# A change to a kernel

A Trainium2 kernel in raw Bass. Each change is traced through the code before it is run; then its result is given, and at the end why.

## The inputs

From the reference program:

~~~python
D_MODEL = 1024
BATCH = 1
SEQ = 1024
DEPTH = 1
BLOCK = 128
FOX_HEADS = 8
FOX_HD = 64
SWA_HEADS = 8
SWA_KV = 2
SWA_HD = 64
WINDOW = 128
POOL_WINDOWS = (2, 4, 8, 16)
POOL_GROUPS = 4
POOL_GW = 128
POOL_W = POOL_GROUPS * POOL_GW
CONV_W = 512
CONV_K = 31
N_BRANCH = 4
PEER_HEADS = 8
PEER_DQ = 256
N_KEYS = 128
N_EXPERTS = N_KEYS * N_KEYS
PEER_TOPK = 16
PEER_CHUNK = 128
LN_EPS = 1e-5
ALPHA = (2 * DEPTH) ** 0.25
BETA = (8 * DEPTH) ** -0.25
IN_SIZES = (FOX_HEADS * FOX_HD, FOX_HEADS * FOX_HD, FOX_HEADS * FOX_HD, FOX_HEADS,
            SWA_HEADS * SWA_HD, SWA_KV * SWA_HD, SWA_KV * SWA_HD,
            POOL_W, 2 * CONV_W, N_BRANCH * D_MODEL)
D_IN = 3 * FOX_HEADS * FOX_HD + FOX_HEADS + SWA_HEADS * SWA_HD + 2 * SWA_KV * SWA_HD + POOL_W + 2 * CONV_W + N_BRANCH * D_MODEL
kernel_name = "fox_pool_conv_swa_peer_deepnorm_hybrid"
_drawn_inputs = setup_inputs
def setup_inputs(seed: int = 0) -> dict:
    key = jax.random.key(seed)
    ks = jax.random.split(key, 32)
    n = lambda k, shape: jax.random.normal(k, shape, jnp.float32)
    L, D = DEPTH, D_MODEL
    return {
        "x": n(ks[0], (BATCH, SEQ, D)),
        "w_in": n(ks[1], (L, D, D_IN)) * D ** -0.5,
        "b_f": 3.0 + 0.5 * n(ks[2], (L, FOX_HEADS)),
        "swa_sinks": 0.5 * n(ks[3], (L, SWA_HEADS)),
        "pool_w": n(ks[4], (L, POOL_GROUPS, POOL_GW, POOL_GW)) * POOL_GW ** -0.5,
        "pool_scale": 1.0 + 0.1 * n(ks[5], (L, POOL_W)),
        "dw_w": n(ks[6], (L, CONV_K, CONV_W)) * CONV_K ** -0.5,
        "dw_b": 0.02 * n(ks[7], (L, CONV_W)),
        "conv_ln_g": 1.0 + 0.1 * n(ks[8], (L, CONV_W)),
        "conv_ln_b": 0.02 * n(ks[9], (L, CONV_W)),
        "p_fox": n(ks[10], (L, FOX_HEADS * FOX_HD, D)) * (FOX_HEADS * FOX_HD) ** -0.5 * BETA,
        "p_swa": n(ks[11], (L, SWA_HEADS * SWA_HD, D)) * (SWA_HEADS * SWA_HD) ** -0.5 * BETA,
        "p_pool": n(ks[12], (L, POOL_W, D)) * POOL_W ** -0.5 * BETA,
        "p_conv": n(ks[13], (L, CONV_W, D)) * CONV_W ** -0.5 * BETA,
        "w_out": n(ks[14], (L, D, D)) * D ** -0.5 * BETA,
        "ln1_g": 1.0 + 0.1 * n(ks[15], (L, D)),
        "ln1_b": 0.02 * n(ks[16], (L, D)),
        "peer_wq": n(ks[17], (L, D, PEER_HEADS * PEER_DQ)) * D ** -0.5,
        "peer_k1": n(ks[18], (L, N_KEYS, PEER_DQ // 2)) * (PEER_DQ // 2) ** -0.5,
        "peer_k2": n(ks[19], (L, N_KEYS, PEER_DQ // 2)) * (PEER_DQ // 2) ** -0.5,
        "peer_u": n(ks[20], (L, N_EXPERTS, D)) * D ** -0.5,
        "peer_v": n(ks[21], (L, N_EXPERTS, D)) * BETA,
        "ln2_g": 1.0 + 0.1 * n(ks[22], (L, D)),
        "ln2_b": 0.02 * n(ks[23], (L, D)),
    }
def setup_inputs(seed=0):
    import zlib
    import numpy as np
    out = dict(_drawn_inputs(seed))
    spreads = {}
    factors = {'swa_sinks': 3.414, 'dw_b': 3.362, 'conv_ln_b': 4.731, 'ln2_b': 2.923}
    for name, (base, spread) in spreads.items():
        noise = np.random.default_rng([zlib.crc32(name.encode()), seed]).standard_normal(out[name].shape)
        drawn = base * np.exp(spread * noise) if base else spread * noise
        out[name] = __import__('jax').numpy.asarray(drawn.astype(out[name].dtype))
    for name, factor in factors.items():
        out[name] = (out[name] * factor).astype(out[name].dtype)
    return out
~~~

## The kernel

This version passes the check below. Parts that the changes do not touch are left out, as marked.

~~~python
from contextlib import ExitStack
import concourse.bass as bass
from concourse import mybir
import numpy as np
ALU = mybir.AluOpType
ACT = mybir.ActivationFunctionType
AX = mybir.AxisListType
F32 = mybir.dt.float32
F16 = mybir.dt.float16
BF16 = mybir.dt.bfloat16
U32 = mybir.dt.uint32
P = 128
D = 1024
T = 1024
KD = D // P
NCH = T // P
H = 8
# ... lines 18 to 20 left out
TOPK = 16
NKEY = 128
NSEL = H * TOPK
NEXP = NKEY * NKEY
ND = NCH // 2
DT = ND * P
NU = 2
NV = 8
# ... lines 29 to 31 left out
ALPHA = 2.0 ** 0.25
WS = 256.0
# ... lines 34 to 52 left out
def project(nc, ctx, M, A):
    sem = lambda n: ctx.enter_context(nc.semaphore(n))
    Tt, xh, xl, hc, cacc, wf, wh, wl, pa, pb, sq, rs = (
        M[n] for n in "T xh xl hc cacc wf wh wl pa pb sq rs".split())
    ps = M["ps"]
    cv = M["chan"]
    yT_pool, yT_conv = M["yT_pool"], M["yT_conv"]
    w_in = [sem("w_in0"), sem("w_in1")]
# ... lines 61 to 69 left out
        sem(n) for n in "mean_mm centred squared sq_used conv_std normed silu".split())
# ... lines 71 to 81 left out
        for dst, src in M["const_loads"]:
# ... lines 83 to 89 left out
    def _(act):
        def split(b, s):
            act.wait_ge(w_in[s], b * 8 + (16 - 8 * s))
            act.activation(wh[s][:], wf[s][:], ACT.Copy, scale=WS)
            act.activation(wf[s][:], wf[s][:], ACT.Copy, scale=WS).then_inc(w_scaled, 1)
# ... lines 95 to 129 left out
        for b in range(24, B_ALL):
# ... lines 131 to 147 left out
            if b == 28:
# ... lines 149 to 152 left out
                for g in range(4):
                    act.wait_ge(silu, g + 1)
                    act.activation(yT_conv[:, g, :, 0, :], cacc[:, g, :].rearrange("p (a b) -> p a b", a=NCH),
                                   ACT.Copy).then_inc(conv_hi, 1)
# ... lines 157 to 173 left out
    def _(pe):
        def unit(s, half, by_token, first=False):
# ... lines 176 to 190 left out
        def block_of(b, s, by_token, first=False):
            pe.wait_ge(w_ready, b + 1)
            for half in range(2):
                if not first:
                    pe.wait_ge(evac, 2 * b + (half - 3))
                unit(s, half, by_token, first)
# ... lines 197 to 233 left out
        for half in range(2):
# ... lines 235 to 240 left out
    def _(dve):
# ... lines 242 to 249 left out
        for g in range(4):
            dve.wait_ge(sig, g + 1)
            nc.vector.tensor_tensor(hc[:, g, CK - 1:], Tt[:, S_CA + g, :], Tt[:, S_CG + g, :],
                                    ALU.mult).then_inc(h_done, 1)
        dve.wait_ge(h_done, 4)
        dve.wait_ge(c_in, 16 * len(M["const_loads"]))
        with dve.Fori(0, 2) as q:
            for k in range(CK):
                for r in range(2):
# ... lines 259 to 265 left out
                    else:
                        dve.wait_ge(tap, q * (2 * CK) + (2 * k + r - 1))
                        nc.vector.scalar_tensor_tensor(acc, src, w, acc, ALU.mult, ALU.add).then_inc(tap, 1)
        dve.wait_ge(evac, 2 * 12)
        n = 0
        for g in range(4):
# ... lines 272 to 274 left out
            for s in range(g + 1):
                src, dst = bufs[s % 2], bufs[(s + 1) % 2]
                dve.wait_ge(d_pool, n)
                nc.vector.tensor_tensor(dst[:, 16:], src[:, 16:], src[:, 16 - 2 ** s:16 + T - 2 ** s],
                                        ALU.add).then_inc(d_pool, 1)
# ... lines 280 to 282 left out
            nc.vector.tensor_tensor(M["p16"][:], R[:, 16:32], M["rc"][:, g, :], ALU.mult).then_inc(d_pool, 1)
# ... lines 284 to 298 left out
        for g in range(4):
            nc.vector.tensor_tensor(cacc[:, g, :], cacc[:, g, :], rs[:], ALU.mult).then_inc(normed, 1)
# ... lines 301 to 304 left out
        for g in range(4):
            dve.wait_ge(pool_hi, g + 1)
            nc.vector.scalar_tensor_tensor(
                yT_pool[:, g, :, 1, :], ps[:, 4 + 2 * (g % 2):6 + 2 * (g % 2), :].rearrange("p a (b c) -> p (a b) c", b=4),
                cv[:, 3, g:g + 1], yT_pool[:, g, :, 0, :], ALU.mult, ALU.subtract).then_inc(pool_lo, 1)
def attention(nc, ctx, M, A):
    sem = lambda n: ctx.enter_context(nc.semaphore(n))
    Tt, ps = M["T"], M["ps"]
# ... lines 313 to 338 left out
    f_abs, f_exp, f_ln, f_z, f_c = (sem(n) for n in "f_abs f_exp f_ln f_sig f_cum".split())
    cb_mm, cb_done = sem("decay_mm"), sem("decay_copied")
    s_done, s_read, p_done = sem("scores"), sem("scores_read"), sem("probs")
# ... lines 342 to 345 left out
    ws_done, ws_max, ws_exp, ws_den, ws_pv, ws_y = (
        sem(n) for n in "swa_scores swa_max swa_exp swa_den swa_pv swa_y".split())
# ... lines 348 to 351 left out
    def copied(ins, g):
        ins.then_inc(t_copied[g % 2], 1)
# ... lines 354 to 356 left out
    def _(act):
# ... lines 358 to 363 left out
        def copy_group(g):
            kind = groups[g][0]
            bank = ps[:, 4 + g % 2, :]
# ... lines 367 to 374 left out
            elif kind == "y":
                _, j, q = groups[g]
                act.activation(yT_fox[:, j, q, 0, :], bank[:, 0:P], ACT.Copy).then_inc(y_hi, 1)
# ... lines 378 to 384 left out
            else:
                _, n = groups[g]
                act.activation(yT_swa[:, :, n, 0, :], bank.rearrange("p (a b) -> p a b", a=4),
                               ACT.Copy).then_inc(y_hi, 1)
        for i in range(2 * H):
            act.wait_ge(cb_mm, i + 1)
            act.activation(cb[:, i // 2, 512 * (i % 2):512 * (i % 2) + 512], ps[:, 6 + i % 2, :],
                           ACT.Copy).then_inc(cb_done, 1)
        for u in range(NU + 3):
            if u < NU:
                W = (units[u][1] + 1) * P
                act.wait_ge(s_read, u + 1)
                act.activation(sb[u % 3][:, 0:W], sb[u % 3][:, 0:W], ACT.Exp, scale=-1.0,
                               bias=nb[:, u % 4:u % 4 + 1], accum_out=rsum[:, u % 4:u % 4 + 1]).then_inc(p_done, 1)
# ... lines 399 to 403 left out
        def swa_exps(n):
            k0 = P if n == 0 else 0
# ... lines 406 to 423 left out
    def _(pe):
        def scores(u):
# ... lines 426 to 439 left out
        def turn(g):
            group_free(pe, g)
            kind = groups[g][0]
            bank = ps[:, 4 + g % 2, :]
# ... lines 444 to 460 left out
        def values(u):
            j, q, r = units[u]
            for g in fox_groups[u]:
                pe.wait_ge(t_copied[g % 2], g // 2 + 1)
            if u >= 2:
                pe.wait_ge(y_done, u - 1)
            for b in range(q + 1):
                m = pe.matmul(ps[:, 6 + u % 2, 0:HD], pt[u % 2][:, b, :],
                              Tt[:, S_VF + j, b * P + r * HD:b * P + r * HD + HD], start=b == 0, stop=b == q)
            m.then_inc(pv, 1)
# ... lines 471 to 478 left out
        for u in range(NU + 2):
            if u + 1 < NU:
                scores(u + 1)
            if u < NU:
                pe.wait_ge(p_done, u + 1)
# ... lines 484 to 490 left out
        def swa_scores(n):
            k0 = P if n == 0 else 0
# ... lines 493 to 529 left out
    def _(dve):
# ... lines 531 to 540 left out
        nc.vector.tensor_tensor_scan(ft[:], M["ones_t"][:], fz[:], 0.0, ALU.mult, ALU.add).then_inc(f_z, 1)
        dve.wait_ge(f_z, 3)
        nc.vector.tensor_scalar(M["negc"][:], ft[:], -1.0 / SC, None, ALU.mult).then_inc(f_c, 1)
        def copy_group(g):
            kind = groups[g][0]
            bank = ps[:, 4 + g % 2, :]
# ... lines 547 to 554 left out
            elif kind == "y":
                _, j, q = groups[g]
                dve.wait_ge(y_hi, j * NCH + q + 1)
# ... lines 558 to 566 left out
            else:
                _, n = groups[g]
                dve.wait_ge(y_hi, 4 * NCH + n + 1)
                copied(nc.vector.tensor_tensor(yT_swa[:, :, n, 1, :], bank.rearrange("p (a b) -> p a b", a=4),
                                               yT_swa[:, :, n, 0, :], ALU.subtract), g)
        def finish(u):
            j, q, r = units[u]
            dve.wait_ge(p_done, u + 1)
# ... lines 575 to 578 left out
            nc.vector.tensor_scalar(Tt[:, S_QF + j, c:c + HD], ps[:, 6 + u % 2, 0:HD],
                                    rsum[:, u % 4:u % 4 + 1], None, ALU.mult).then_inc(y_done, 1)
        dve.wait_ge(cb_done, 2 * H)
        for u in range(NU + 3):
            if u < NU:
# ... lines 584 to 589 left out
                nc.vector.tensor_tensor_reduce(
                    sb[u % 3][:, 0:W], ps[:, b0:b0 + 2, :].rearrange("p a b -> p (a b)")[:, 0:W],
                    cb[:, 2 * j + r, 0:W], -SC, 3e38, ALU.add, ALU.min, nb[:, u % 4:u % 4 + 1]).then_inc(s_read, 1)
# ... lines 593 to 599 left out
        def swa_max(n):
            k0 = P if n == 0 else 0
# ... lines 602 to 609 left out
            nc.vector.tensor_scalar(M["wnb"][:], M["wnb"][:], -1.0, None, ALU.mult).then_inc(ws_max, 1)
        def swa_finish(n):
            dve.wait_ge(ws_pv, n + 1)
            for r in range(2):
                ins = nc.vector.tensor_tensor(
# ... lines 615 to 618 left out
            ins.then_inc(ws_y, 1)
# ... lines 620 to 638 left out
def merge(nc, ctx, M, A):
    sem = lambda n: ctx.enter_context(nc.semaphore(n))
    Tt, ps, xh, xl, sf, sh, sl, sg, tmp = (M[n] for n in "T ps xh xl sf sh sl sg tmp".split())
# ... lines 642 to 646 left out
    gate_mm, y_mm, gate, product = sem("gate_mm"), sem("y_mm"), sem("gate"), sem("product")
# ... lines 648 to 664 left out
    def _(act):
        def split(i, s):
            act.wait_ge(s_in[s], 8 * i + (16 - 8 * s))
            act.activation(sh[s][:], sf[s][:], ACT.Copy, scale=WS)
            act.activation(sf[s][:], sf[s][:], ACT.Copy, scale=WS).then_inc(scaled, 1)
# ... lines 670 to 715 left out
    def _(dve):
        nc.vector.memset(tmp[0][:], 0.0).then_inc(free, 4)
        for t in range(3):
            dve.wait_ge(first_high, t + 1)
            third = slice(4 * t, 4 * t + 4)
            ins = nc.vector.scalar_tensor_tensor(sl[0][:, third, :], sf[0][:, third, :], WS, sh[0][:, third, :],
                                                 ALU.mult, ALU.subtract)
        ins.then_inc(ready, 1)
        with dve.Fori(0, NQ) as cq:
            for b in range(NB):
                for c in range(NCH):
# ... lines 727 to 730 left out
                    if b == 0:
                        nc.vector.scalar_tensor_tensor(out, ps[:, 4 + c % 4, 0:CW], RWS, sg[c % 4][:],
                                                       ALU.mult, ALU.mult).then_inc(free, 1)
                    else:
                        nc.vector.scalar_tensor_tensor(tmp[c % 2][:], ps[:, 4 + c % 4, 0:CW], RWS, sg[c % 4][:],
                                                       ALU.mult, ALU.mult).then_inc(free, 1)
                        dve.wait_ge(free, i + 5)
                        nc.vector.tensor_tensor(out, out, tmp[c % 2][:], ALU.add)
SEQ = [("m", 0), ("m", 1), ("m", 2), ("x", 0), ("m", 3), ("x", 1), ("m", 4), ("x", 2), ("m", 5), ("x", 3),
       ("m", 6), ("x", 4), ("m", 7), ("x", 5), ("x", 6), ("x", 7)]
M_STEP = {c: i for i, (kind, c) in enumerate(SEQ) if kind == "m"}
X_STEP = {c: i for i, (kind, c) in enumerate(SEQ) if kind == "x"}
# ... lines 743 to 762 stand in the diff
    for n in range(NROW):
        if n == 64:
            last[5], last[6] = 48, 49
        s = min(last, key=lambda k: (last[k], k))
        prev.append(last[s])
        last[s] = n
        count[s] += 1
        slot.append(s)
# ... lines 771 to 834 stand in the diff
    Tt, ps, ident = M["T"], M["ps"], M["ident"]
# ... lines 836 to 844 stand in the diff
    sc = sco[:].rearrange("p (b n) -> p b n", n=NKEY)
    oh = sco[:].rearrange("p (e a) -> p e a", a=16)
    wo = Tt[:, S_WO:S_WO + 8, :].bitcast(F16).rearrange("p k (h c) -> p k h c", h=2)
    wof = [Tt[:, S_WOF + i, :] for i in range(2)]
    wqt = [Tt[:, 10 + i, :] for i in range(2)]
    xin = [Tt[:, 8 + i, :] for i in range(2)]
    x1t = Tt[:, 0:4, :].rearrange("p a (b t) -> p (a b) t", b=2)
    ut = [Tt[:, 4 + i, :].rearrange("p (k e) -> p k e", k=KD) for i in range(NUT)]
# ... lines 853 to 859 stand in the diff
    x1 = [Tt[:, S_X1 + c, :] for c in range(NCH)]
    kt, iota, cand, v16, ix, top, pos, posf = (
        M[n] for n in "kt iota cand v16 ix top pos posf".split())
    idx, gg, hid, pick, pt, gh16 = (M[n] for n in "idx_all gg_all hid_all pick pick_t gh16".split())
# ... lines 864 to 869 left out
    ln_in, keys_in = sem("ln_in"), sem("keys_in")
    wo_high, wo_ready = sem("wo_high"), sem("wo_ready")
    fold_mm, fold_hi, fold_lo = sem("fold_mm"), sem("fold_hi"), sem("fold_lo")
    turned, t_hi, t_lo, mix, summed, normed = (sem(n) for n in "turned t_hi t_lo mix_mm summed normed".split())
    s_mm, s_out, s_stored, x1_stored = (sem(n) for n in "s_mm s_out s_stored x1_stored".split())
    sc_in, sc_free, exp_in, exp_out = (sem(n) for n in "sc_in sc_free exp_in exp_out".split())
# ... lines 876 to 879 left out
    dense_mm, dense_out = sem("dense_turned"), sem("dense_x1t")
    u_in = [sem(f"u_in{i}") for i in range(NUT)]
    h_mm, h_out = sem("h_mm"), sem("h_out")
# ... lines 883 to 894 stand in the diff
        return x1[c]
    @block.sync
    def _(sp):
# ... lines 898 to 903 left out
        sp.dma_start(ln[:], A["ln"][:, 0:2]).then_inc(ln_in, 16)
        sp.dma_start(iota[:], A["iota"]).then_inc(ln_in, 16)
# ... lines 906 to 911 left out
        for i, (kind, c) in enumerate(SEQ):
            if kind == "m":
# ... lines 914 to 916 left out
                if c % 2:
                    sp.wait_ge(normed, c + 1)
                    sp.dma_start(A["x1"][c // 2], x1[c]).then_inc(x1_stored, 16)
            else:
                sp.wait_ge(s_out, 4 * c + 4)
                sp.dma_start(A["scores"][c], stage[:]).then_inc(s_stored, 16)
                if c == 0:
                    sp.wait_ge(s_stored, 16)
                    sp.dma_start(sco[:], A["scores"][0]).then_inc(sc_in, 16)
                elif c == 2:
                    sp.wait_ge(sc_free, 1)
                    sp.dma_start(sco[:], A["scores"][1]).then_inc(sc_in, 16)
        sp.wait_ge(x1_stored, 16 * ND)
        sp.wait_ge(s_stored, 16 * NCH)
        def choice_load(k):
            sp.wait_ge(sc_free, k)
            sp.dma_start(sco[:], A["scores"][CHOICES[k]]).then_inc(sc_in, 16)
        def weights_store(w):
            sp.wait_ge(w_out, 32 * w + 32)
            for a in range(4):
# ... lines 937 to 983 stand in the diff
            sp.dma_start(out[P * c:P * c + P, :], dense[d]).then_inc(stored, 16)
            if d < 2:
                sp.dma_start(again[d], A["x1"][d + 2]).then_inc(again_in, 16)
        sp.wait_ge(stored, 16 * ND)
        sp.wait_ge(sparse_stored, 16 * ND)
        sp.wait_ge(again_in, 16 * ND)
    @block.gpsimd
    def _(pool):
        def finished(g):
            c = 2 * g
            pool.wait_ge(sparse_done, g + 1)
            pool.dma_start(out[P * c:P * c + P, :], x1[c]).then_inc(sparse_stored, 16)
        for n in range(NROW):
            g, r = divmod(n, 2 * NSEL)
            if r == 0:
                pool.wait_ge(chosen, g + 1)
            if n % 4 == 0 and R_PREV[n + 3] >= 0:
                pool.wait_ge(used, max(R_PREV[n:n + 4]) + 1)
            e = r % NSEL
# ... lines 1003 to 1019 stand in the diff
        def turn(i):
            kind, c = SEQ[i]
            if i:
# ... lines 1023 to 1025 left out
            for k in range(KD):
                m = pe.transpose(ps[:, k // 4, P * (k % 4):P * (k % 4) + P], x1[c][:, P * k:P * k + P], ident[:])
# ... lines 1028 to 1069 left out
        for i, (kind, c) in enumerate(SEQ):
            if i + 1 < len(SEQ):
                turn(i + 1)
            (mixed if kind == "m" else scored)(i, c)
        for d in range(ND):
            if d >= 2:
                pe.wait_ge(dense_out, d - 1)
            for k in range(KD):
                m = pe.transpose(ps[:, 2 + 2 * (d % 2) + k // 4, P * (k % 4):P * (k % 4) + P],
                                 x1[2 * d + 1][:, P * k:P * k + P], ident[:])
            m.then_inc(dense_mm, 1)
        pe.wait_ge(dense_out, ND)
        pe.wait_ge(s_out, 4 * NCH)
        def table_block(u):
# ... lines 1084 to 1090 stand in the diff
        def turn_picks(w):
            pe.wait_ge(picked, w + 1)
            if w:
                pe.wait_ge(tri_out, w)
# ... lines 1095 to 1097 left out
        def weight_group(w, q):
            n = 32 * w + q
            pe.wait_ge(a_done, n + 1)
            if n >= 3:
                pe.wait_ge(w_out, n - 2)
            for t in range(4):
                dst = ps[:, 1 + n % 3, P * t:P * t + P]
# ... lines 1105 to 1111 stand in the diff
                if at <= u < at + 16:
                    for q in range(2 * (u - at), 2 * (u - at) + 2):
                        weight_group(w, q)
# ... lines 1115 to 1136 stand in the diff
            act.wait_ge(turned, i + 1)
            if i >= 2:
                kind, c = SEQ[i - 2]
                act.wait_ge(*((mix, c + 1) if kind == "m" else (s_mm, 4 * c + 4)))
            act.activation(hp[i % 2][0], ps[:, 0:2, :].rearrange("p a b -> p (a b)"), ACT.Copy).then_inc(t_hi, 1)
        def exps(k):
            act.wait_ge(exp_in, k + 1)
            act.activation(gx[:], gx[:], ACT.Exp).then_inc(exp_out, 1)
        high(0)
        for b in range(2 * H):
# ... lines 1147 to 1152 left out
            if b < KD:
                if b >= 2:
                    act.wait_ge(wo_in[b % 2], 16 * (b // 2))
                act.activation(wo[:, b, 0, :], wof[b % 2], ACT.Copy, scale=WS).then_inc(wo_high, 1)
# ... lines 1157 to 1175 left out
        def pick_copies(w):
# ... lines 1177 to 1180 left out
            act.activation(pt[:, 0:2, :].rearrange("p a b -> p (a b)"), ps[:, 0, 0:2 * P], ACT.Copy).then_inc(tri_hi, 1)
            act.activation(gh16[:], ps[:, 0, 2 * P:3 * P], ACT.Copy, scale=GS)
            act.activation(pt[:, 2, :], ps[:, 0, 2 * P:3 * P], ACT.Copy, scale=GS).then_inc(tri_hi, 1)
            act.wait_ge(tri_hi, 2 * w + 2)
            act.activation(pt[:, 3, :], gh16[:], ACT.Copy).then_inc(tri_out, 1)
            act.wait_ge(tri_lo, w + 1)
            act.wait_ge(tri_out, w + 1)
        def gated(w, q):
# ... lines 1189 to 1192 left out
            for t in range(4):
                tok = slice(4 * q + t, 4 * q + t + 1)
                act.activation(ah[:, n % 4, t, :], o1[:, n % 4, t, :], ACT.Copy, scale=pt[:, 3, tok])
                ins = act.activation(o1[:, n % 4, t, :], o1[:, n % 4, t, :], ACT.Copy, scale=pt[:, 2, tok])
            ins.then_inc(a_done, 1)
        def weights_out(w, q):
# ... lines 1199 to 1202 left out
            act.activation(wst[:, :, 4 * q:4 * q + 4], ps[:, 1 + n % 3, :].rearrange("p (t i) -> p i t", t=4),
                           ACT.Copy, scale=1.0 / GS).then_inc(w_out, 1)
        def hid_out(g):
            act.wait_ge(used, 2 * NSEL * g + NSEL)
            act.activation(hid[:, g % 2, :], hid[:, g % 2, :], ACT.Gelu).then_inc(hid_gelu, 1)
# ... lines 1208 to 1214 stand in the diff
                    for q in range(2):
                        gated(w, q)
                if at <= u < at + 16:
                    for q in range(2 * (u - at), 2 * (u - at) + 2):
                        weights_out(w, q)
                    for q in range(2 * (u - at) + 2, min(2 * (u - at) + 4, 32)):
                        gated(w, q)
            act.wait_ge(h_mm, u + 1)
            if u >= 4:
                act.wait_ge(h_st[u % 4], 16 * (u // 4))
            act.activation(hout[u % 4], ps[:, 4 + u % 4, :], ACT.Gelu).then_inc(h_out, 1)
# ... lines 1226 to 1262 stand in the diff
        def layer_norm(row):
            gain, shift = ln[:, 0, :], ln[:, 1, :]
            for i in range(2):
                nc.vector.bn_stats(st[:, i, :], row[:, 512 * i:512 * i + 512])
# ... lines 1267 to 1269 left out
            nc.vector.scalar_tensor_tensor(row, row, mv[:, 0:1], gain, ALU.subtract, ALU.mult)
            nc.vector.tensor_scalar(rs[:, 1:2], mv[:, 1:2], EPS, None, ALU.add)
            dve.drain()
            nc.vector.tensor_scalar(rs[:, 2:3].bitcast(U32), rs[:, 1:2].bitcast(U32), 1, None, ALU.logical_shift_right)
            nc.vector.tensor_scalar(rs[:, 1:2], rs[:, 1:2], -0.5, None, ALU.mult)
# ... lines 1275 to 1287 left out
        def first_norm(c):
# ... lines 1289 to 1292 left out
            nc.vector.scalar_tensor_tensor(x1[c], ps[:, 2 + 2 * (c % 2):4 + 2 * (c % 2), :].rearrange("p a b -> p (a b)"),
                                           RWS, xin[c % 2], ALU.mult, ALU.add).then_inc(summed, 1)
            dve.drain()
            layer_norm(x1[c]).then_inc(normed, 1)
        def choose(c, k):
# ... lines 1298 to 1390 left out
            elif k in (129, 132):
                s = (k - 129) // 3
                ins = nc.vector.tensor_reduce(keys_of[:, s, :], oh, AX.X, ALU.add)
                if s:
                    ins.then_inc(sc_free, 1)
# ... lines 1396 to 1411 left out
            elif k == 135:
                dst = pick[:, (c // 2) % 2, 2, :] if c % 2 else gg[:, (c // 2) % 2, :]
                nc.vector.tensor_tensor(dst.rearrange("p (h k) -> p h k", h=H), gx[:].rearrange("p (h k) -> p h k", h=H),
                                        gsum[:].rearrange("p (h o) -> p h o", o=1).to_broadcast([P, H, TOPK]),
                                        ALU.mult).then_inc(picked if c % 2 else chosen, 1)
                dve.drain()
        def onehots(w, q):
            n = 32 * w + q
            if n == 0:
                dve.wait_ge(s_stored, 16 * NCH)
                dve.wait_ge(x1_stored, 16 * ND)
                dve.wait_ge(dense_mm, ND)
            if q == 0:
                dve.wait_ge(tri_hi, 2 * w + 2)
                nc.vector.tensor_tensor(pt[:, 2, :], pt[:, 2, :], gh16[:], ALU.subtract).then_inc(tri_lo, 1)
            if n >= 4:
                dve.wait_ge(w_mm, n - 3)
            keys = iota[:].rearrange("p (o n) -> p o n", o=1).to_broadcast([P, 4, NKEY])
            for f, dst in ((1, o2), (0, o1)):
                ins = nc.vector.tensor_tensor(
                    dst[:, n % 4, :, :],
                    pt[:, f, 4 * q:4 * q + 4].rearrange("p (t o) -> p t o", o=1).to_broadcast([P, 4, NKEY]), keys,
# ... lines 1434 to 1457 stand in the diff
            layer_norm(x1[2 * g]).then_inc(sparse_done, 1)
# ... lines 1459 to 1473 stand in the diff
                dve.drain()
            src = ring[R_SLOT[n]]
            dve.wait_ge(landed[R_SLOT[n]], 16 * R_USE[n])
            if r < NSEL:
                nc.vector.tensor_tensor_reduce(src, src, x1[2 * g], 1.0, 0.0, ALU.mult, ALU.add,
                                               hid[:, g % 2, e:e + 1]).then_inc(used, 1)
            elif e < 2:
                nc.vector.tensor_scalar(acc[e], src, hid[:, g % 2, e:e + 1], None, ALU.mult).then_inc(used, 1)
            else:
                dve.wait_ge(used, n - 1)
                nc.vector.scalar_tensor_tensor(acc[e % 2], src, hid[:, g % 2, e:e + 1], acc[e % 2], ALU.mult, ALU.add
                                               ).then_inc(used, 1)
            if r == 2 * NSEL - 1:
                dve.drain()
                nc.vector.tensor_tensor(acc[0], acc[0], acc[1], ALU.add)
                dve.drain()
                nc.vector.scalar_tensor_tensor(x1[2 * g], x1[2 * g], ALPHA, acc[0], ALU.mult, ALU.add)
# ... lines 1491 to 1497 stand in the diff
        for b in range(2 * H):
            for a in range(2):
                u = 2 * b + a
                dve.wait_ge(fold_hi, u + 1)
                nc.vector.scalar_tensor_tensor(
                    mp[:, 1, 4 * a:4 * a + 4, P * b:P * b + P], ps[:, 4 + u % 4, :].rearrange("p (j n) -> p j n", j=4),
                    WS, mp[:, 0, 4 * a:4 * a + 4, P * b:P * b + P], ALU.mult, ALU.subtract).then_inc(fold_lo, 1)
            if b < KD:
                dve.wait_ge(wo_high, b + 1)
                nc.vector.scalar_tensor_tensor(wo[:, b, 1, :], wof[b % 2], WS, wo[:, b, 0, :], ALU.mult,
                                               ALU.subtract).then_inc(wo_ready, 1)
        for i, (kind, c) in enumerate(SEQ):
# ... lines 1510 to 1516 left out
            if i == X_STEP[2]:
                for k in range(70, NT):
                    choose(0, k)
            for n in range(*D_ROWS.get(i, (0, 0))):
                row(n)
# ... lines 1522 to 1537 stand in the diff
    keep = lambda n, s, d: ctx.enter_context(nc.sbuf_tensor(n, s, d))
    M = {}
    M["T"] = keep("tiles", [P, NSLOT, T], F32)
    M["ps"] = ctx.enter_context(nc.psum_tensor("ps", [P, 8, 512], F32))
# ... lines 1542 to 1544 left out
    def pair_view(ap):
        return ap.bitcast(F16).rearrange("p j (q h c) -> p j q h c", q=NCH, h=2)
    M["yT_fox"] = pair_view(Tt[:, S_QF:S_QF + 4, :])
# ... lines 1548 to 1554 stand in the diff
    with ExitStack() as early:
        sb = lambda n, s, d: early.enter_context(nc.sbuf_tensor(n, s, d))
        M["xh"], M["xl"] = sb("x_hi_t", [P, KD, T], F16), sb("x_lo_t", [P, KD, T], F16)
# ... lines 1558 to 1616 left out
        for n, name, shape, dt in (
                ("kt", "keys_t", [P, 2, NKEY], F32), ("iota", "iota_sb", [P, NKEY], F32),
                ("st", "bn_st", [P, 2, 6], F32), ("mv", "bn_mv", [P, 2], F32), ("rstd", "rstd", [P, 3], F32),
                ("idx_all", "expert_ids", [P, ND, NSEL], U32), ("gg_all", "gates", [P, 2, NSEL], F32),
                ("hid_all", "hidden_sums", [P, 2, NSEL], F32), ("pick", "picks", [P, 2, 3, NSEL], F32),
                ("pick_t", "picks_t", [P, 4, P], F32), ("gh16", "gate_hi", [P, P], F16),
# ... lines 1623 to 1633 left out
def layout(x, w_in, b_f, swa_sinks, pool_w, pool_scale, dw_w, dw_b, conv_ln_g, conv_ln_b,
# ... lines 1635 to 1640 left out
    at = dict(zip(names, zip(np.cumsum([0] + sizes[:-1]), sizes)))
# ... lines 1642 to 1644 left out
    wt = np.concatenate([cols[n] for n in "ca cg po qs qf kf ks vf vs".split()], 1)
# ... lines 1646 to 1649 left out
    def rows(v):
# ... lines 1651 to 1693 left out
    A = {n: nc.dram_tensor(n, a.shape, mybir.dt.from_np(a.dtype), kind="ExternalInput").ap()
         for n, a in arrays.items()}
# ... lines 1696 to 1700 left out
~~~

## The check

Each version is built for the chip and then run in the instruction-level simulator with its race detector on. The run must end, and the outputs must be finite and agree with the reference within bounds. A version can fail by a data race, a semaphore race, a deadlock, NaN or inf, wrong values, a read of memory that it has not written, or a refusal by the build. The simulator fills memory that was never written with NaN and refuses most reads of bytes that still belong to an earlier tile. The race detector takes semaphore waits and drains, with what follows from them, as order. Queue order serves between TensorE's matmuls and transposes, except in the row-tile case below; on another engine it does not order a compute instruction's write after an earlier compute instruction's read, whatever the distance. It also counts as data races, when nothing orders them, two engines on one PSUM bank and 32-partition quadrant, reads included; two matmuls from different row tiles of one tiling mode into one bank and quadrant; and two Pool instructions in which different Q7 cores both read or both write the same 16 partitions, the cores being counted from each operand's start partition. A wait on an engine's compute instruction covers its earlier compute instructions. Most reads of SBUF or PSUM bytes last written under another tensor's name are refused, padding included.

## Change 1, to the kernel above

~~~diff
--- before.py
+++ after.py
@@ -743,20 +743,11 @@
 GS = 4096.0
 ROOT_GUESS = float(0x5F3759DF)
 NROW = 2 * ND * NSEL
-CHOICES = [0, 1, 3, 5, 2, 7, 4, 6]
+CHOICES = [0, 1, 3, 2, 5, 7, 4, 6]
 NT = 136
-WINDOW_AT = [4, 24, 44, 64]
-NPRE = 80
-GB = 8
-NG = NEXP // P // GB
-COMPUTED = [3, 5, 7, 9, 11, 13]
-NPR, NVT, NHT, NUT = 20, 8, 4, 4
-ROW_FUSED = 322
-def block_order():
-    early = iter(range(NPRE))
-    late = iter(range(NPRE, NEXP // P))
-    return [next(late if j // GB in COMPUTED else early) for j in range(NEXP // P)]
-BLOCK = block_order()
+WINDOW_AT = [8, 38, 68, 98]
+NBLK = NEXP // P
+NV, NUT = 6, 4
 def ring_tables():
     last = {s: -1 for s in range(5)}
     slot, use, prev, count = [], [], [], {s: 0 for s in range(7)}
@@ -771,64 +762,42 @@
         use.append(count[s])
     return slot, use, prev
 R_SLOT, R_USE, R_PREV = ring_tables()
-def pass_rows():
-    cost = [41.0 if 1 <= h <= 24 else 27.4 for h in range(2 * NG)]
-    total = sum(cost[:31])
-    rows, at = [], 0.0
-    for h in range(2 * NG + 1):
-        rows.append(int(ROW_FUSED + (NROW - 2 - ROW_FUSED) * min(at / total, 1.0)))
-        at += cost[min(h, 31)]
-    return rows
-PASS_ROW = pass_rows()
-def product_rows():
-    done = 12
-    at = {}
-    for j in range(done):
-        at.setdefault(ROW_FUSED + 2 + 2 * j, []).append(j)
-    for h in range(2 * NG):
-        s, hf = divmod(h, 2)
-        nxt = s + 1 in COMPUTED
-        upto = min(GB * (s + 1) + 6 if nxt and not hf else GB * (s + 2) + (2 if not hf else 4), NEXP // P)
-        a, b = PASS_ROW[h], PASS_ROW[h + 1]
-        new = list(range(done, upto))
-        for i, j in enumerate(new):
-            at.setdefault(max(a + 6 + (b - a - 4) * i // max(len(new), 1), ROW_FUSED + 2 + 2 * j), []).append(j)
-        done = max(done, upto)
-    return at
-PRODUCT_AT = product_rows()
-PRODUCT_ROW = {j: n for n, js in PRODUCT_AT.items() for j in js}
-SUM_AT = {min(PASS_ROW[h + 1] + 5, NROW + h): h for h in range(2 * NG - 1)}
-def prefix_loads(j):
-    return sum(1 for i in range(NHT, j + 1) if i % NHT == j % NHT and BLOCK[i] < NPRE)
-H_LOAD_AT = {}
-for _j in range(NHT, NEXP // P):
-    if BLOCK[_j] < NPRE:
-        H_LOAD_AT.setdefault(min(PRODUCT_ROW[_j - NHT] + 8, NROW - 1), []).append(_j)
-GELU_HID = {g: next(h for h in range(2 * NG) if PASS_ROW[h + 1] > 256 * g + 128 or h == 2 * NG - 1)
-            for g in range(1, ND)}
-FOUR = {320: 4, 520: 6}
-EXP_LATE = {c: next(h for h in range(2 * NG) if PASS_ROW[h + 1] > n + 62) for n, c in FOUR.items()}
-def spread(first, rows, lead=0):
-    n = NT - lead
-    return {first + i: (lead + n * i // rows, lead + n * (i + 1) // rows) for i in range(rows)}
+CHOICE_BLOCKS = {3: (2, 30), 2: (30, 52), 5: (52, 66), 7: (70, 96), 4: (98, 124)}
+def block_rows():
+    rows, at = [], 42.0
+    for u in range(NBLK):
+        rows.append(int(at))
+        pairs = any(w - 1 <= u < w + 15 for w in WINDOW_AT)
+        left = 8.8 if any(w <= u < w + 16 for w in WINDOW_AT) else 7.1
+        left -= 2.8 if pairs else 0.0
+        left -= sum(0.36 * NT / (b - a) for a, b in CHOICE_BLOCKS.values() if a <= u < b)
+        at += max(left, 1.0) / 1.31
+    return rows + [int(at)]
+BLOCK_ROW = block_rows()
+ROW_VALUES = BLOCK_ROW[NBLK]
+def block_of(n):
+    return max(u for u in range(NBLK) if BLOCK_ROW[u] <= n)
+PRODUCT_AT = {}
+for _j in range(NBLK):
+    PRODUCT_AT.setdefault(ROW_VALUES + 2 + (NROW - 26 - ROW_VALUES) * _j // NBLK, []).append(_j)
 def choice_rows():
-    at = {}
-    def put(c, table):
-        for n, (a, b) in table.items():
-            at.setdefault(n, []).append((c, a, b))
-    put(1, spread(3, 38))
-    put(3, spread(44, 38))
-    put(5, spread(114, 38))
-    put(2, spread(184, 24))
-    put(7, spread(210, 36))
-    put(4, spread(320, 62))
-    put(6, spread(520, 62))
-    return at
-CHOICE_AT = choice_rows()
+    at, turn = {}, {}
+    spans = {c: (BLOCK_ROW[a], BLOCK_ROW[b]) for c, (a, b) in CHOICE_BLOCKS.items()}
+    spans[1], spans[6] = (3, 41), (524, 590)
+    for c, (a, b) in spans.items():
+        for i in range(b - a):
+            k0, k1 = NT * i // (b - a), NT * (i + 1) // (b - a)
+            at.setdefault(a + i, []).append((c, k0, k1))
+            if k0 <= 123 < k1:
+                turn[c] = a + i
+    return at, turn
+CHOICE_AT, EXP_ROW = choice_rows()
+EXP_AT = {c: block_of(n) for c, n in EXP_ROW.items() if 42 <= n < ROW_VALUES}
+HID_AT = {g: block_of(2 * NSEL * g + NSEL - 1) for g in range(ND) if 2 * NSEL * g + NSEL <= ROW_VALUES}
 ONEHOT_AT = {}
-for _w, _n in enumerate((42, 112, 182, 252)):
-    for _q in range(32):
-        ONEHOT_AT.setdefault(_n + 2 * _q, []).append((_w, _q))
+for _w, _u in enumerate(WINDOW_AT):
+    for _i in range(16):
+        ONEHOT_AT[BLOCK_ROW[_u - 1 + _i]] = [(_w, 2 * _i), (_w, 2 * _i + 1)]
 D_ROWS = {X_STEP[3]: (0, 8), X_STEP[4]: (8, 16), X_STEP[5]: (16, 24), X_STEP[6]: (24, 32), X_STEP[7]: (32, 40)}
 def ffn(nc, ctx, M, A, out):
     sem = lambda n: ctx.enter_context(nc.semaphore(n))
@@ -836,9 +805,9 @@
     big, hl, ln, stage, sco = (M[n] for n in "big hl ln stage sco".split())
     mp = big[:].bitcast(F16).rearrange("p (h k n) -> p h k n", h=2, k=KD)
     wst = big[:].rearrange("p (i t) -> p i t", t=P)
-    pr = [big[:, DT * j:DT * j + DT] for j in range(NPR)]
-    vt = [big[:, DT * (NPR + j):DT * (NPR + j) + DT] for j in range(NVT)]
-    ht = [big[:, DT * (NPR + NVT + j):DT * (NPR + NVT + j) + DT] for j in range(NHT)]
+    vt = [big[:, D * j:D * j + D] for j in range(NV)]
+    gt, ht, wt = ([big[:, D * NV + DT * (j + o):D * NV + DT * (j + o) + DT] for j in range(k)]
+                  for o, k in ((0, NV), (NV, NV), (2 * NV, 4)))
     hp = [[hl[:, a, b, :] for b in range(2)] for a in range(2)]
     acc = [hl[:, a, :, :].rearrange("p b c -> p (b c)").bitcast(F32) for a in range(2)]
     hout = [ln[:, i // 2, DT * (i % 2):DT * (i % 2) + DT] for i in range(4)]
@@ -853,7 +822,6 @@
     o2 = Tt[:, 17, :].bitcast(F16).rearrange("p (s t n) -> p s t n", s=4, t=4)
     ah = Tt[:, 19, :].bitcast(F16).rearrange("p (s t n) -> p s t n", s=4, t=4)
     o1 = stage[:, 1024:2048].bitcast(F16).rearrange("p (s t n) -> p s t n", s=4, t=4)
-    half_sum = [stage[:, DT * t:DT * t + DT] for t in range(4)]
     dense = [Tt[:, 13 + 2 * d, :] for d in range(ND)]
     again = [sco[:, 0:D], sco[:, D:2 * D]]
     ring = [Tt[:, i, :] for i in (10, 11, 20, 21)] + [M["extra"][:]] + xin
@@ -883,12 +851,9 @@
     h_st = [sem(f"h_stored{i}") for i in range(4)]
     tri_mm, tri_hi, tri_out, tri_lo = (sem(n) for n in "tri_mm tri_hi tri_out tri_lo".split())
     o_done, a_done, w_mm, w_out, w_st = (sem(n) for n in "onehots gated w_mm w_out w_stored".split())
-    w_in = [sem(f"w_in{i}") for i in range(NPR // 4)]
-    v_in = [sem(f"v_in{i}") for i in range(NVT // 2)]
-    h_in = [sem(f"h_in{i}") for i in range(NHT)]
-    h_first = sem("h_first")
+    v_in = [sem(f"v_in{i}") for i in range(NV)]
     sc_late, sparse_stored = sem("sc_late"), sem("sparse_stored")
-    p_done, v_mm, v_out, added = (sem(n) for n in "products v_mm v_out added".split())
+    p_done, v_used = sem("products"), sem("v_used")
     sparse_done, dense_done, again_in, stored = (sem(n) for n in "sparse_done dense_done again_in stored".split())
     block = ctx.enter_context(nc.Block())
     def t_src(c):
@@ -937,47 +902,32 @@
                 sp.dma_start(A["weights"][32 * a:32 * a + 32, :, P * w:P * w + P].rearrange("b e t -> e b t"),
                              wst[:, 32 * a:32 * a + 32, :]).then_inc(w_st, 16)
         choice_load(2)
+        weights_store(0)
         choice_load(3)
-        weights_store(0)
         choice_load(4)
         weights_store(1)
         choice_load(5)
         weights_store(2)
         choice_load(6)
         weights_store(3)
-        def weights_load(j):
-            if j < NEXP // P:
-                sp.dma_start(pr[j % NPR], A["weights"][BLOCK[j]]).then_inc(w_in[j // 4 % (NPR // 4)], 16)
-        def value_load(h, i):
-            if h < 2 * NG:
-                s, hf = divmod(h, 2)
-                sp.dma_start(vt[i], A["v_blocks"][BLOCK[GB * s + i], :, DT * hf:DT * hf + DT]).then_inc(v_in[i // 2], 16)
+        def value_block(j):
+            s = j % NV
+            sp.dma_start(vt[s], A["v_blocks"][j]).then_inc(v_in[s], 16)
+            sp.wait_ge(h_st[j % 4], 16 * (j // 4 + 1))
+            sp.dma_start(ht[s], A["h"][j]).then_inc(v_in[s], 16)
+            sp.dma_start(gt[s], A["weights"][j]).then_inc(v_in[s], 16)
         sp.wait_ge(w_st, 64 * ND)
-        for j in range(4):
-            weights_load(j)
-            b = BLOCK[j]
-            sp.wait_ge(h_st[b % 4], 16 * (b // 4 + 1))
-            sp.dma_start(ht[j], A["h"][b]).then_inc(h_first, 16)
-            value_load(0, j)
-        for j in range(4, GB):
-            weights_load(j)
-            value_load(0, j)
-        for j in range(GB, NPR):
-            weights_load(j)
+        for j in range(NV):
+            value_block(j)
         for i in range(4):
-            sp.wait_ge(h_st[i], 16 * (NPRE // 4))
+            sp.wait_ge(h_st[i], 16 * (NBLK // 4))
         sp.dma_start(ln[:], A["ln"][:, 2:4]).then_inc(ln_in, 16)
-        for h in range(2 * NG):
-            s, hf = divmod(h, 2)
-            for i in range(GB):
-                sp.wait_ge(v_mm, GB * h + i + 1)
-                value_load(h + 1, i)
-                if hf:
-                    weights_load(GB * s + i + NPR)
-            if h == 26:
-                sp.wait_ge(sc_free, NCH)
-                for d in range(2):
-                    sp.dma_start(again[d], A["x1"][d]).then_inc(again_in, 16)
+        for j in range(NV, NBLK):
+            sp.wait_ge(v_used, j - NV + 1)
+            value_block(j)
+        sp.wait_ge(sc_free, NCH)
+        for d in range(2):
+            sp.dma_start(again[d], A["x1"][d]).then_inc(again_in, 16)
         for d in range(ND):
             sp.wait_ge(dense_done, d + 1)
             c = 2 * d + 1
@@ -1003,17 +953,13 @@
             nc.gpsimd.indirect_dma_start(
                 ring[R_SLOT[n]], None, A["u" if r < NSEL else "v"],
                 bass.IndirectOffsetOnAxis(ap=idx[:, g, e:e + 1], axis=0)).then_inc(landed[R_SLOT[n]], 16)
-            if n == 400:
+            if n == 510:
                 pool.wait_ge(sc_free, 7)
                 pool.dma_start(sco[:], A["scores"][CHOICES[7]]).then_inc(sc_late, 16)
             if r == 140 and g > 1:
                 finished(g - 1)
-            if n == 2 * NSEL + NSEL + 20:
+            if n == 610:
                 finished(0)
-            for j in H_LOAD_AT.get(n, ()):
-                b = BLOCK[j]
-                pool.wait_ge(p_done, j - NHT + 1)
-                pool.dma_start(ht[j % NHT], A["h"][b]).then_inc(h_in[j % NHT], 16)
         finished(ND - 1)
     @block.tensor
     def _(pe):
@@ -1084,7 +1030,7 @@
             pe.wait_ge(u_in[u % NUT], 16 * (u // NUT + 1))
             if u >= 4:
                 pe.wait_ge(h_out, u - 3)
-            bank = (4 if u < NPRE else 0) + u % 4
+            bank = 4 + u % 4
             for k in range(KD):
                 m = pe.matmul(ps[:, bank, :], ut[u % NUT][:, k, :], x1t[:, k, :], start=k == 0, stop=k == KD - 1)
             m.then_inc(h_mm, 1)
@@ -1105,7 +1051,7 @@
                 pe.matmul(dst, o2[:, n % 4, t, :], ah[:, n % 4, t, :], start=True, stop=False)
                 m = pe.matmul(dst, o2[:, n % 4, t, :], o1[:, n % 4, t, :], start=False, stop=True)
             m.then_inc(w_mm, 1)
-        for u in range(NPRE):
+        for u in range(NBLK):
             for w, at in enumerate(WINDOW_AT):
                 if u == at - 1:
                     turn_picks(w)
@@ -1115,22 +1061,15 @@
             table_block(u)
         pe.wait_ge(w_out, 32 * ND)
         pe.wait_ge(tri_out, ND)
-        pe.wait_ge(h_out, NPRE)
-        for h in range(2 * NG):
-            s, hf = divmod(h, 2)
-            if h:
-                pe.wait_ge(v_out, 4 * h)
-            for i in range(GB):
-                j = GB * s + i
-                pe.wait_ge(v_in[i // 2], 32 * h + 32)
-                pe.wait_ge(p_done, j + 1)
-                for t in range(ND):
-                    m = pe.matmul(ps[:, 4 + t, :], pr[j % NPR][:, P * t:P * t + P], vt[i], start=i == 0,
-                                  stop=i == GB - 1)
-                m.then_inc(v_mm, 1)
-            if 1 <= h <= 24:
-                for u in range(NPRE + 2 * h - 2, NPRE + 2 * h):
-                    table_block(u)
+        pe.wait_ge(h_out, NBLK)
+        for j in range(NBLK):
+            pe.wait_ge(v_in[j % NV], 48 * (j // NV + 1))
+            pe.wait_ge(p_done, j + 1)
+            for t in range(ND):
+                for half in range(2):
+                    m = pe.matmul(ps[:, 2 * t + half, :], wt[j % 4][:, P * t:P * t + P],
+                                  vt[j % NV][:, DT * half:DT * half + DT], start=j == 0, stop=j == NBLK - 1)
+            m.then_inc(v_used, 1)
     @block.scalar
     def _(act):
         def high(i):
@@ -1208,7 +1147,7 @@
         def next_table(u):
             if u + NUT < NEXP // P:
                 act.dma_start(ut[u % NUT], A["u_t"][u + NUT]).then_inc(u_in[u % NUT], 16)
-        for u in range(NPRE):
+        for u in range(NBLK):
             for w, at in enumerate(WINDOW_AT):
                 if u == at - 1:
                     pick_copies(w)
@@ -1226,37 +1165,17 @@
             next_table(u)
             act.wait_ge(h_out, u + 1)
             act.dma_start(A["h"][u], hout[u % 4]).then_inc(h_st[u % 4], 16)
-            if u == 2:
+            if u == 1:
                 exps(1)
-            if u == 12:
-                exps(2)
-            if u == 26:
-                hid_out(0)
-            if u == 31:
-                exps(3)
-            if u == 48:
-                exps(4)
-            if u == 57:
-                exps(5)
-        for h in range(2 * NG):
-            for c, at in EXP_LATE.items():
-                if at == h:
+            for c, at in EXP_AT.items():
+                if at == u:
                     exps(CHOICES.index(c))
-            for g, at in GELU_HID.items():
-                if at == h:
+            for g, at in HID_AT.items():
+                if at == u:
                     hid_out(g)
-            act.wait_ge(v_mm, GB * h + GB)
-            if h:
-                act.wait_ge(added, h)
-            for t in range(ND):
-                act.activation(half_sum[t], ps[:, 4 + t, :], ACT.Copy).then_inc(v_out, 1)
-            if 1 <= h <= 24:
-                for u in range(NPRE + 2 * h - 2, NPRE + 2 * h):
-                    j = GB * COMPUTED[(u - NPRE) // GB] + (u - NPRE) % GB
-                    act.wait_ge(h_mm, u + 1)
-                    act.wait_ge(p_done, j - NHT + 1)
-                    act.activation(ht[j % NHT], ps[:, u % 4, :], ACT.Gelu).then_inc(h_out, 1)
-                    next_table(u)
+        exps(7)
+        for g in range(len(HID_AT), ND):
+            hid_out(g)
     @block.vector
     def _(dve):
         st, mv, rs = M["st"], M["mv"], M["rstd"]
@@ -1434,24 +1353,11 @@
                     ALU.is_equal)
             ins.then_inc(o_done, 1)
         def product(j):
-            dve.wait_ge(w_in[j // 4 % (NPR // 4)], 64 * (j // NPR + 1))
-            if j < NHT:
-                dve.wait_ge(h_first, 16 * NHT)
-            elif BLOCK[j] < NPRE:
-                dve.wait_ge(h_in[j % NHT], 16 * prefix_loads(j))
-            else:
-                dve.wait_ge(h_out, BLOCK[j] + 1)
-            nc.vector.tensor_tensor(pr[j % NPR], pr[j % NPR], ht[j % NHT], ALU.mult).then_inc(p_done, 1)
-        def add_half(h):
-            s, hf = divmod(h, 2)
-            for t in range(ND):
-                dst = dense[t][:, DT * hf:DT * hf + DT]
-                dve.wait_ge(v_out, 4 * h + t + 1)
-                if s == 0:
-                    ins = nc.vector.tensor_copy(dst, half_sum[t])
-                else:
-                    ins = nc.vector.tensor_tensor(dst, dst, half_sum[t], ALU.add)
-            ins.then_inc(added, 1)
+            s = j % NV
+            dve.wait_ge(v_in[s], 48 * (j // NV + 1))
+            if j >= 4:
+                dve.wait_ge(v_used, j - 3)
+            nc.vector.tensor_tensor(wt[j % 4], gt[s], ht[s], ALU.mult).then_inc(p_done, 1)
         def second_norm(g):
             if g == 0:
                 dve.wait_ge(ln_in, 48)
@@ -1459,15 +1365,13 @@
         def row(n):
             g, r = divmod(n, 2 * NSEL)
             e = r % NSEL
+            for w, q in ONEHOT_AT.get(n, ()):
+                onehots(w, q)
             for c, a, b in CHOICE_AT.get(n, ()):
                 for k in range(a, b):
                     choose(c, k)
-            for w, q in ONEHOT_AT.get(n, ()):
-                onehots(w, q)
             for j in PRODUCT_AT.get(n, ()):
                 product(j)
-            if n in SUM_AT:
-                add_half(SUM_AT[n])
             if r == NSEL:
                 dve.wait_ge(hid_gelu, g + 1)
                 nc.vector.tensor_tensor(hid[:, g % 2, :], hid[:, g % 2, :], gg[:, g % 2, :], ALU.mult)
@@ -1491,7 +1395,7 @@
                 dve.drain()
                 if g:
                     second_norm(g)
-            if n == 3 * NSEL:
+            if n == 590:
                 second_norm(0)
         low(0)
         dve.wait_ge(ln_in, 32)
@@ -1522,16 +1426,11 @@
         dve.wait_ge(s_mm, 4 * NCH)
         for n in range(D_ROWS[X_STEP[7]][1], NROW):
             row(n)
-        for n in sorted(k for k in PRODUCT_AT if k >= NROW):
-            for j in PRODUCT_AT[n]:
-                product(j)
-        for n in sorted(k for k in SUM_AT if k >= NROW):
-            add_half(SUM_AT[n])
-        add_half(2 * NG - 1)
-        dve.drain()
+        dve.wait_ge(v_used, NBLK)
         for d in range(ND):
             dve.wait_ge(again_in, 16 * (2 if d < 2 else 4))
-            nc.vector.scalar_tensor_tensor(dense[d], again[d % 2], ALPHA, dense[d], ALU.mult, ALU.add)
+            nc.vector.scalar_tensor_tensor(dense[d], again[d % 2], ALPHA,
+                                           ps[:, 2 * d:2 * d + 2, :].rearrange("p a b -> p (a b)"), ALU.mult, ALU.add)
             dve.drain()
             layer_norm(dense[d]).then_inc(dense_done, 1)
 def build_mix(nc, ctx, A, out):
@@ -1548,7 +1447,7 @@
     M["yT_pool"] = pair_view(Tt[:, S_PO:S_PO + 4, :])
     M["yT_swa"] = pair_view(Tt[:, S_QS:S_QS + 4, :])
     A = dict(A)
-    for n, shape in (("weights", (NEXP // P, P, DT)), ("h", (NPRE, P, DT)), ("scores", (NCH, P, 2 * H * NKEY)),
+    for n, shape in (("weights", (NEXP // P, P, DT)), ("h", (NBLK, P, DT)), ("scores", (NCH, P, 2 * H * NKEY)),
                      ("x1", (ND, P, D))):
         A[n] = nc.dram_tensor(n + "_kept", shape, F32, kind="Internal").ap()
     A["v_blocks"] = A["v"].rearrange("(b e) c -> b e c", e=P)
~~~

### Trace

1. Hunks in order.
 - Tables: CHOICES is reordered, WINDOW_AT becomes [8, 38, 68, 98], NV=6, and BLOCK_ROW, PRODUCT_AT, CHOICE_AT, EXP_AT and HID_AT are new.
 - `big` is recut into vt, gt, ht, wt. `half_sum` goes. v_in becomes six semaphores, v_used is new, and w_in, h_in, h_first, v_mm, v_out and added go.
 - SP: `weights_store(0)` moves before `choice_load(3)`; value_block loads follow, then ln and again.
 - Pool: the score load moves to row 510, `finished(0)` to row 610, and the h loads go.
 - PE: 128 table blocks in banks 4-7, then value matmuls over banks 0-7.
 - ACT: 128 blocks, with exps and hid_out placed by table.
 - DVE: product uses wt, the onehots precede the choices, and `second_norm(0)` moves from row 384 to 590. The tail reads PSUM.
 - The DRAM `h` grows to NBLK blocks.

2. Space in `big`. vt takes 6*1024 = 6144 columns, gt and ht 3072 each, wt 4*512 = 2048, in all 14336. The old layout used 32*512 = 16384 and wst spans 128*128 = 16384, so the new views fit. The first loads come after `sp.wait_ge(w_st, 64 * ND)`, that is 256, or 16 stores of 16. wt[0] is written by DVE after `v_in[0] >= 48`, which follows that wait. The wst stores have then finished.

3. Row table by hand. BLOCK_ROW: u=0 42, u=2 52, u=7 73, u=8 75, u=23 123, u=30 153, u=37 179, u=52 221, u=66 260, u=67 266, u=70 278, u=83 319, u=96 372, u=97 377, u=113 428, u=124 473, u=128 495. Spans: choice 1 rows 3-40, choice 3 52-152, choice 2 153-220, choice 5 221-259, choice 7 278-371, choice 4 381-472, choice 6 524-589. They do not overlap and follow CHOICES. ROW_VALUES is 495.

4. Do the windows get their picks? Window 0 starts onehots at row 73 after choice 1 ends at 40. Window 1 starts at 179 after choice 3 ends at 152. Window 2 starts at 266 after 259, and window 3 at 377 after 371. Gathers for g=1 need choice 2, done at row 220 before 256; g=2 needs choice 4, done by 472 before 512; g=3 needs choice 6, done by 589 before 768. These orders hold.

5. Can SP block the choices? `weights_store(0)` waits for w_out 32. DVE issues the last onehots of window 0 at BLOCK_ROW[22], near row 120, while choice 2's scores are needed only at row 153. Store 1 needs onehots up to row 221, before row 278. Store 2 needs onehots up to BLOCK_ROW[82], near 316, before row 381. Pool issues the last scores at 510 once sc_free reaches 7 (row 472), and choice 6 starts at 524. No cycle.

6. ACT side. exps(1) follows block 1, and DVE reaches choice 1's k=123 at row 37. HID_AT holds g=0 (row 127, block 23) and g=1 (row 383, block 97). After the loop come exps(7), then hid_out(2) and hid_out(3), which matches the rows 583 or so, 639 and 895. No wait inversion appears.

7. Value phase. v_in[s] gets three DMAs of 16 per use. The next use of slot s is issued after `v_used >= j - NV + 1`, and v_used j-5 implies product j-6 read gt and ht and the wait on its full 48. So 48*(j//NV+1) is met by that use's own increments only. wt[j%4] is rewritten after v_used j-3, which means matmul j-4 is done. For j=4 that is v_used 1. PE writes eight banks after w_out 128, tri_out 4 and h_out 128. The 2 KiB bank limit is kept at N=512. Each bank holds one accumulation group with start at j=0, so nothing clears another group's bits.

8. Tail operands. DVE waits v_used 128, then reads one PSUM input plus the SBUF `again`. One PSUM tensor input is legal by the Trainium skill's PSUM page. The `again` loads come after sc_free 8, so sco is free.

9. DVE's second norm. `second_norm` waits only in one branch: `if g == 0: dve.wait_ge(ln_in, 48)`, followed by `layer_norm(x1[2 * g]).then_inc(sparse_done, 1)`. Who calls it first? `row(n)` has `if r == 2 * NSEL - 1:` with `if g: second_norm(g)`. With NSEL=128, n=511 gives g=1, r=255, so second_norm(1) runs at row 511. The g=0 call is now at `if n == 590`. Before, it was at 384, ahead of 511. The order is now 1, 0, 2, 3.

10. Does anything else order the ln2 load before row 511? `layer_norm` reads `gain, shift = ln[:, 0, :], ln[:, 1, :]`. SP writes ln with `sp.dma_start(ln[:], A["ln"][:, 2:4]).then_inc(ln_in, 16)` after six value_blocks and all the h_st waits. Products placed by row 511 are at 497 + 503*j//128: rows 497, 500, 504, 508 for j=0..3; j=4 falls at 512. They wait v_in[0..3] at 48, all from DMAs issued before the ln load. No wait on ln_in sits between. Conversely SP's ln DMA waits on w_st and h_st, neither of which depends on DVE's row 511. The DMA write and the DVE read of ln are ordered neither way.

11. Is ACT involved too? `hout[i]` is `ln[:, i // 2, DT * (i % 2):...]`, written by Gelu for blocks up to u=127. Product 3 guarantees h_st of block 3 and, through w_st, blocks to about 113; choice 4's exp before row 472 places ACT near block 121. Blocks after that write ln without an order against the row 511 read. This is a second unordered pair on the same bytes.

12. The sparse output. second_norm(1) raises sparse_done to 1 at row 511. Pool's `finished(0)` at 610 waits for sparse_done 1 and stores x1[0], whose norm runs at row 590. Pool issues a group after used values that may reach back only a few rows, up to about row 605. That may order it in effect, so the certain pair remains the one in step 10.

13. Weighing. Space, windows, banks and value slots close. The fault is the missing ln_in wait ahead of the first executed second norm. It is unordered on every schedule, so a race detector should report it. Wrong values in chunk 2 would depend on the timing and come later, at the comparison. The forecast is a data race on `ln` around row 511.

Verdict before the run: it fails with a data race (chance of passing: 4 in 100).

### Result

The version failed with a data race.

~~~text
RaceCondition: Single-core race (core 0)
READ(ln_sb) without proper synchronization with prior op WRITE(ln_sb) that updates ln_in to 48, but this READ only waited on ln_in >= 32. The prior op is SDMA packets on HWDGE queue of SP (qSPDynamicHW) engines 0,1,2,3,4,5,6,7,8,9,10,11,12,13,14,15 (#151 on engine 0).
Prior Instruction I-8382 :  SP DMACopy wait:S[h_stored3]>=512 out=[dt.float32@ln_sb_set:[[2048, 128], [1, 2048]]] in=[dt.float32@ln_set+2048:[[4096, 128], [1, 2048]]] queue=qSPDynamicHW mode=Copy oob_is_err=True cce_op=AluOpType.bypass single_packet=False ant_dge_precooked=True  update:S[ln_in]+=16
Current Instruction I-23741 : DVE TensorScalarPtr out=[dt.float32@tiles_set+14336:[[22528, 128], [1, 1024]]] in=[dt.float32@tiles_set+14336:[[22528, 128], [1, 1024]], dt.float32@bn_mv_set:[[2, 128], [1, 1]], dt.float32@ln_sb_set:[[2048, 128], [1, 1024]]] op0=AluOpType.subtract reverse0=False op1=AluOpType.mult reverse1=False apply_transpose=False is_tensor_scalar_addr=False is_scalar_tensor_tensor=True is_tensor_tensor_scan=False negate_second_output=False 
~~~

## Trying a fix

Steps 9 and 10 found it: I-23741, group 1's norm at row 511, reads `ln_sb` with `ln_in` known only to 32, against I-8382's 48. Steps 11 and 12 share the cause. Running both norms at row 590, group 0 first, restores the wait and `sparse_done`'s meaning.

~~~diff
--- before.py
+++ after.py
@@ -1394,8 +1394,10 @@
                 nc.vector.scalar_tensor_tensor(x1[2 * g], x1[2 * g], ALPHA, acc[0], ALU.mult, ALU.add)
                 dve.drain()
-                if g:
+                if g > 1:
                     second_norm(g)
             if n == 590:
                 second_norm(0)
+                dve.drain()
+                second_norm(1)
         low(0)
         dve.wait_ge(ln_in, 32)
~~~

`second_norm(0)` now comes first and waits for `ln_in` 48, which also covers the `hout` stores. `sparse_done` 1 means `x1[0]` for `finished(0)` at 610; count 2 follows before Pool's `finished(1)` at 652. Rows 512 to 590 leave `x1[2]` alone, and the drain parts the shared norm scratch. The total remains four. The main risk is a fault beyond row 511, in the value phase or the PSUM tail, which the first run never reached; its counts close on paper. Chance of passing: 84 in 100.

The patched version passed the check.

The run confirms that both norms at row 590, group 0 first, close the race, though the patched version was not run on a chip. The added drain was not tested alone. Group 1's norm gives up its place at row 511; an unconditional wait in `second_norm` would, on paper, also cure the read, but no run shows it. The forecast's "which the first run never reached" is too wide: products 0 to 3 stand at rows 497 to 508.

## Why change 1 failed

The deciding rule is the message's: a read of what an SP DMA wrote needs a wait that covers the write. Before the change the guarded call stood at row 384, and its wait covered rows 511 and later. A chip can be harmed too: the Trainium skill's DMA page says that only the full semaphore count shows that the data landed. No chip run shows it.

The trace in hindsight. The forecast was right, and for the reported cause: steps 9 and 10 decided it.

Two side numbers are false. Step 6 has "g=1 (row 383, block 97)"; choice 4 starts at row 381 with block 98, so row 383 is in block 98. Step 5 has "sc_free reaches 7 (row 472)"; k = 132 of choice 4 falls at 381 + 89 = 470. Neither changes a conclusion.

Step 11's pair stands in the code: the choice 4 exponential is at row 464, block 121, so blocks 122 to 127 may write `ln` unordered, if the left-out choice lines wait for it. The message does not name it. The patched version lacks it, since `ln_in` 48 follows every h_st wait.

Step 12's doubt closes: Pool waits for used >= 605 before its gather of row 608, and norm 0 at row 590 comes before DVE's row 604. The count of `sparse_done` alone did not give that order in the failing version; in the patched version it does.

To carry over. When a change moves a call that carries a one-time semaphore wait, list all calls of that helper in execution order and check that the guarded one still comes first, or that some other wait covers each call before it. A guard keyed on an index alone protects only the calls from that index's turn on.
